# A change to a kernel

A Trainium2 kernel in raw Bass. Each change is traced through the code before it is run; then its result is given, and at the end why.

## The inputs

From the reference program:

~~~python
D_MODEL = 1024
BATCH = 1
SEQ = 256
DEPTH = 2
N_A_LAYERS = DEPTH // 2
N_B_LAYERS = DEPTH - N_A_LAYERS
LRU_WIDTH = 1280
LRU_BLOCK = 256
LRU_HEADS = LRU_WIDTH // LRU_BLOCK
CONV_WIDTH = 4
LRU_C = 8.0
N_HEADS = 8
N_KV_HEADS = 4
HEAD_DIM = 128
KV_GROUP = N_HEADS // N_KV_HEADS
MOBA_BLOCK = 256
MOBA_TOPK = 3
Q_CHUNK = 16
REL_BUCKETS = 32
REL_MAX_DIST = 128
D_FF = -(-8 * D_MODEL // (3 * 256)) * 256
RMS_EPS = 1e-6
NEG_INF = -1e30
PLE_DIM = 256
D_MIX = D_MODEL
MLA_HEADS = 8
MLA_NOPE = 64
MLA_ROPE = 32
MLA_V = 64
Q_LORA = 256
KV_LORA = 128
DIL_HEADS = 8
DIL_HEAD_DIM = 64
DIL_CONFIGS = ((128, 1), (512, 4), (2048, 16))
D_FF_2 = 2816
MACARON = 0.5
ROPE_THETA = 10000.0
EPS = 1e-6
Q_BLOCK = 128
NEG = -1e30
N_NORMS = 8
MLA_WIDTH = MLA_HEADS * MLA_V
DIL_WIDTH = DIL_HEADS * DIL_HEAD_DIM
N_IN = Q_LORA + KV_LORA + MLA_ROPE + 3 * DIL_WIDTH
_drawn_inputs = setup_inputs
def setup_inputs(seed=0):
    out = dict(first_inputs(seed))
    for name, value in second_inputs(seed + 1).items():
        if name != "x":
            out[name + "_2"] = value
    return out
def setup_inputs(seed=0):
    import zlib
    import numpy as np
    out = dict(_drawn_inputs(seed))
    spreads = {}
    factors = {'norm_mix': 8.0,
     'norm_ffn': 6.23,
     'lru_b_gates': 8.0,
     'kv_mod_b': 3.214,
     'kv_norm': 8.0,
     'rel_bias': 3.537,
     'q_norm_2': 8.0,
     'kv_norm_2': 4.403,
     'group_out_norm_2': 3.312}
    for name, (base, spread) in spreads.items():
        noise = np.random.default_rng([zlib.crc32(name.encode()), seed]).standard_normal(out[name].shape)
        drawn = base * np.exp(spread * noise) if base else spread * noise
        out[name] = __import__('jax').numpy.asarray(drawn.astype(out[name].dtype))
    for name, factor in factors.items():
        out[name] = (out[name] * factor).astype(out[name].dtype)
    return out
~~~

## The kernel

This version passes the check below. Parts that the changes do not touch are left out, as marked.

~~~python
import math
from contextlib import ExitStack
import numpy as np
import concourse.bass as bass
from concourse import mybir
F32 = mybir.dt.float32
F32R = mybir.dt.float32r
I32 = mybir.dt.int32
ALU = mybir.AluOpType
ACT = mybir.ActivationFunctionType
P = 128
S = 256
# ... lines 13 to 15 left out
FJ = DFF // 256
LRU = 1280
LCH = LRU // P
LHEADS = 5
HEADS = 8
# ... lines 21 to 33 left out
B_LOUT = B_GATE + 3
B_FFN0 = B_LOUT + 5
# ... lines 36 to 47 left out
RING = 3
MOD_GROUPS = 7
MOD_RING = 4
MOD_HALF = DINNER // 2
G_MIX0, G_A0, G_B0, G_KV, G_MIX1, G_A1, G_B1 = range(MOD_GROUPS)
N_MIX0 = 0
L_QLAT, L_KVLAT, L_GDIL, L_GMLA = range(4)
NORM_CHUNKS = [CH] + [2, 1, 4, 4] * LAYERS2
A_MIX0, A_FFN0, A_KV, A_MIX1, A_FFN1 = range(5)
# ... lines 57 to 60 left out
U_LRU, U_FFN0, U_MOBA, U_FFN1 = range(4)
# ... lines 62 to 94 left out
def build(nc, stream, mods, x_t, x_d, rows_d, cols_d, onehot, rb_t, masks, pos, p_t, out):
    scratch = nc.dram_tensor("bias_rows", (HEADS, P, 512), F32, kind="Internal").ap()
    with ExitStack() as ctx:
        def sb(name, shape, dt=F32):
            return ctx.enter_context(nc.sbuf_tensor(name, shape, dt))
        def sem(name):
            return ctx.enter_context(nc.semaphore(name))
        bank = [ctx.enter_context(nc.psum_tensor(f"bank{i}", [P, 512], F32)) for i in range(8)]
        raw = sb("raw", [P, RING, DINNER])
        w_hi = sb("w_hi", [P, RING, DINNER], F32R)
        w_lo = sb("w_lo", [P, RING, DINNER], F32R)
        x = sb("x", [P, 2, D])
        x_in = x[:, :, :].rearrange("p t d -> p (t d)").rearrange("p (c s) -> p c s", c=CH)
        a_hi = sb("a_hi", [P, LCH, S], F32R)
        a_lo = sb("a_lo", [P, LCH, S], F32R)
        hid_hi = sb("hid_hi", [P, 2, 2, S], F32R)
        hid_lo = sb("hid_lo", [P, 2, 2, S], F32R)
        sq = sb("sq", [P, CH, S])
# ... lines 113 to 116 left out
        grow = sb("grow", [P, D])
        stat = sb("stat", [P, 48])
        diag = sb("diag", [P, 2, P])
        ones = sb("ones", [P, P])
# ... lines 121 to 125 left out
        lam = sb("lam", [P, 8, LCH])
        shared = sb("shared", [P, 4 * 2048])
        mod_raw = shared[:, 0:4096].rearrange("p (r n) -> p r n", r=2)
        mod_acc = shared[:, 4096:8192].rearrange("p (r n) -> p r n", r=2)
# ... lines 130 to 137 left out
        def area(at, *shape):
            n = int(np.prod(shape))
            v = work[:, at:at + n]
            if len(shape) == 2:
                v = v.rearrange("p (a b) -> p a b", a=shape[0])
            elif len(shape) == 3:
                v = v.rearrange("p (a b c) -> p a b c", a=shape[0], b=shape[1])
            return v
        y_br = area(0, LCH, S)
        xc = area(2560, LCH, S)
        r_g = area(5120, LCH, S)
# ... lines 149 to 154 stand in the diff
        f_one = area(4096, 2, D)
        affine = area(0, CH, S)
        spare = area(0, 4, 512)
        fin_row = area(2048, D)
        ple_g = area(2048, 2, D)
        gate_s = area(0, 2, 512)
        hid = area(1024, 2, 512)
        q_a = area(0, CH, S)
# ... lines 163 to 187 left out
        xp_all = sb("xp", [P, 4 * (S + 3)])
        xp = xp_all[:, :].rearrange("p (b c s) -> p b c s", b=2, c=2)
        rope_r = xp_all[:, 0:4 * S].rearrange("p (k s) -> p k s", k=4)
        eps = sb("eps", [P, 1])
        warm = sb("warm", [P, 1])
        rb_sb = sb("rb_sb", [32, HEADS])
        def col(name, k):
            return cols[:, COL_AT[name] + k:COL_AT[name] + k + 1]
        def modcol(g, k):
# ... lines 197 to 203 stand in the diff
        s_out = sem("out_stored")
        hi_ready, lo_ready, slab_done = sem("hi_ready"), sem("lo_ready"), sem("slab_done")
# ... lines 206 to 212 left out
        grow_landed, gate_row_done, grow_ready = sem("gate_row_landed"), sem("gate_row_made"), sem("gate_row_ready")
        x_landed, fin_landed = sem("x_tokens_landed"), sem("final_row_landed")
        mod_cols = sem("mod_columns_made")
# ... lines 216 to 219 left out
        silu_done, hid_done, hh_ready, hl_ready = sem("silu_done"), sem("hid_done"), sem("hid_hi_ready"), sem("hid_lo_ready")
# ... lines 221 to 223 left out
        row_mm, row_ev = sem("bias_row_made"), sem("bias_row_copied")
        cs_ready = sem("cs_ready")
# ... lines 226 to 244 stand in the diff
        xbr_ready, conv_step, conv_done, y_ready = sem("xbr_copied"), sem("conv_step"), sem("conv_done"), sem("gelu_ready")
# ... lines 246 to 252 stand in the diff
        tr_done, pt_done, pv_done, o_done, oh_done = sem("probs_turned"), sem("probs_t_done"), sem("pv_done"), sem("o_done"), sem("o_hi_done")
        rows_zero, swap_ready = sem("rows_zeroed"), sem("halves_exchanged")
# ... lines 255 to 303 left out
        def _(pool):
            def mod_half(u):
                return mods[u // 2][:, u % 2 * MOD_HALF:(u % 2 + 1) * MOD_HALF]
# ... lines 307 to 315 left out
            nc.gpsimd.memset(ones[:, :], 1.0).then_inc(const_ready, 1)
            for u in range(2 * MOD_RING, 5 * MOD_RING):
                slot, _ = mod_slot(u)
                pool.wait_ge(mod_step, u - 2 * MOD_RING + 1)
                pool.dma_start(mod_slots[slot], mod_half(u)).then_inc(mod_landed[slot], 16)
            def mod_loads(lo, hi):
                with pool.Fori(lo // MOD_RING, hi // MOD_RING) as i:
                    for r in range(MOD_RING):
                        src = mods[bass.ds(i * 2 + r // 2, 1)].rearrange("a p n -> p (a n)")[:, r % 2 * MOD_HALF:(r % 2 + 1) * MOD_HALF]
# ... lines 325 to 362 stand in the diff
            pool.wait_ge(gate_row_done, 4)
            pool.dma_start(mask, masks.rearrange("k p s -> p k s")).then_inc(s_late, 16)
# ... lines 365 to 371 left out
            for l in range(LAYERS2):
# ... lines 373 to 375 left out
                for h in range(4):
                    r = slice(32 * rope_slot(h), 32 * rope_slot(h) + 32)
                    ins = nc.gpsimd.tensor_tensor(out=(k_odd if h % 2 else k_even)[r, h // 2::2, :], in0=kr[r, :].unsqueeze(1).to_broadcast([32, 2, S]),
# ... lines 379 to 381 left out
                for h in range(4):
                    r = slice(32 * rope_slot(h), 32 * rope_slot(h) + 32)
                    ins = nc.gpsimd.tensor_tensor(out=q_mla[r, h::4, :], in0=rt_q[r, 0:2, :], in1=rt_q[r, 2:4, :], op=ALU.add)
# ... lines 385 to 390 left out
        def _(pe):
# ... lines 392 to 430 left out
            def turn_piece(src, ready, p, free=None):
# ... lines 432 to 435 left out
                for c in range(4 * h, 4 * h + 4):
                    mm = pe.transpose(bank[4 + c // 2][:, (c % 2) * S + t * P:(c % 2) * S + (t + 1) * P],
                                      src[:, t, c * P:(c + 1) * P], ident[:, :])
                    if t == 1 and c % 2:
                        mm.then_inc(turned, 1)
# ... lines 441 to 445 left out
            def mean_row(v):
                pe.wait_ge(diag_ready, rows_made(v))
# ... lines 448 to 457 stand in the diff
                at, total = norm_at(n), NORM_CHUNKS[n]
                done = before(NORM_CHUNKS, n)
                for c in range(total):
                    pe.wait_ge(sq_ready, done + c + 1)
                    mm = pe.matmul(bank[stat_bank(n)][:, 0:S], ones[:, :], sq[:, at + c, :], start=(c == 0), stop=(c == total - 1))
                mm.then_inc(stat_ready, 1)
            def keep_warm(n, b=1):
                for _ in range(n):
                    pe.matmul(bank[b][:, 0:P], ones[:, :], ident[:, :], start=True, stop=True)
            def slab_pair(slots, outs, chunk_ready):
                for c in range(CH):
                    pe.wait_ge(nl_ready, chunk_ready + c + 1)
                    for slot, out in zip(slots, outs):
                        for m in range(2):
                            mm = product(out[:, m * S:(m + 1) * S], *weights(slot, c * 256 + m * P, P), a_hi[:, c, :], a_lo[:, c, :],
                                         start=(c == 0 and m == 0), stop=(c == CH - 1))
# ... lines 474 to 487 stand in the diff
                    for k, out in enumerate((bank[par], bank[2 + par])):
                        pe.wait_ge(lo_ready, ready + k)
                        if j is not None:
                            pe.wait_ge(hid_done, j + (f0 - 1))
                        feature_slab(slot + k, out, chunk_ready if k == 0 else None).then_inc(slab_done, 1)
                def down(j, ready, slot, par, first=False, last=False):
                    pe.wait_ge(lo_ready, ready)
                    pe.wait_ge(hl_ready, j + (f0 + 1))
                    sums_slab(slot, hid_hi[:, par], hid_lo[:, par], first, last).then_inc(slab_done, 1)
                pe.wait_ge(lo_ready, b + 2)
# ... lines 498 to 505 stand in the diff
                        group(2 * k + (2 + h), 6 * k + (b + 6 + 3 * h), b + 5 + 3 * h, None, h)
                        down(2 * k + (1 + h), 6 * k + (b + 8 + 3 * h), b + 7 + 3 * h, (1 + h) % 2)
# ... lines 508 to 513 stand in the diff
                def score(k):
                    if k >= 2:
                        pe.wait_ge(sc_done, heads[k] - 1)
                    for t in range(2):
                        out = bank[k % 2][:, 0:P] if t == 0 else bank[k % 2][:, P:384]
                        parts = qk(k, t)
                        for i, (lhs, rhs) in enumerate(parts):
                            mm = pe.matmul(out, lhs, rhs, start=(t == 0 and i == 0), stop=(i == len(parts) - 1), skip_group_check=True)
                    mm.then_inc(qk_done, 1)
                def turn(k):
# ... lines 524 to 527 left out
                    for t in range(3):
                        mm = pe.transpose(bank[2 + k % 2][:, t * P:(t + 1) * P], pr[:, t * P:(t + 1) * P], ident[:, :])
# ... lines 530 to 572 left out
            for hd in range(LHEADS):
# ... lines 574 to 577 left out
                for k in range(2):
# ... lines 579 to 581 left out
                    for c in range(2):
                        for m in range(2):
                            mm = product(bank[b][:, m * S:(m + 1) * S], *weights(s, (hd % 2) * 1024 + c * 512 + k * 256 + m * P, P),
# ... lines 585 to 591 stand in the diff
            keep_warm(12, 3)
            for i in range(LHEADS):
                need_slab(B_LOUT + i)
                pe.wait_ge(zl_ready, i + 1)
                sums_slab(B_LOUT + i, a_hi[:, 2 * i:2 * i + 2], a_lo[:, 2 * i:2 * i + 2], i == 0, i == LHEADS - 1).then_inc(slab_done, 1)
# ... lines 597 to 601 left out
            pe.wait_ge(grow_ready, 2)
            mod_reduce(G_B0, 3, range(8))
            turn_normed(U_LRU)
            def second_row(g):
# ... lines 606 to 612 stand in the diff
            slab_pair((B_KV, B_KV + 1), (bank[0], bank[1]), before(APPLY_CHUNKS, A_KV))
            mod_reduce(G_MIX1, 3)
            for i in range(2, 4):
                need_slab(B_KV + i)
                if i == 3:
                    pe.wait_ge(modc_ready, G_MIX1 + 1)
# ... lines 619 to 767 left out
        def _(act):
            made = [0]
            def split_to(n):
                for s in range(made[0], min(n, SLABS)):
                    act.wait_ge(landed[s % RING], 16 * (s // RING + 1))
                    if s >= RING:
                        act.wait_ge(slab_done, s - RING + 1)
                    act.copy(w_hi[:, s % RING, :], raw[:, s % RING, :]).then_inc(hi_ready, 1)
                made[0] = max(made[0], min(n, SLABS))
# ... lines 777 to 912 left out
            act.activation(lam[:, 0, :], lam_c, ACT.Abs).then_inc(lam_act, 1)
            act.wait_ge(lam_act, 1)
            act.activation(lam[:, 1, :], lam[:, 0, :], ACT.Exp, scale=-1.0).then_inc(lam_act, 1)
# ... lines 916 to 918 left out
            for h in range(HEADS):
                act.wait_ge(row_mm, h + 1)
                act.copy(bias_rows[:, h, :], bank[h % 2][:, :]).then_inc(row_ev, 1)
            rsqrt(N_MIX0, D)
# ... lines 923 to 936 stand in the diff
                act.copy(xp[:, i % 2, :, 3:S + 3], sums[:, :].rearrange("p (c s) -> p c s", c=2))
                for m in range(2):
                    c = 2 * i + m
                    ins = act.activation(xc[:, c, :], sums[:, m * S:(m + 1) * S], ACT.Identity,
                                         scale=col("conv_w", 3 * LCH + c), bias=col("conv_b", c))
# ... lines 942 to 949 left out
            act.wait_ge(slab_done, B_GATE)
            for hd in range(LHEADS):
# ... lines 952 to 958 stand in the diff
                    else:
                        act.wait_ge(gate_done, 2 * hd + k + 1 - sum(h < hd for h in GATE_ENDS))
                    for m in range(2):
                        c = 2 * hd + m
# ... lines 963 to 985 stand in the diff
            ffn(0, B_FFN0)
            split_to(B_KV + 2)
            x_norm(U_FFN0, A_KV, lambda c: scale1[:, 2 * CH + c:2 * CH + c + 1], lambda c: modcol(G_KV, c))
# ... lines 989 to 1001 left out
            def queries(i):
                act.wait_ge(slab_done, B_Q + i + 1)
                act.activation(q_a[:, 2 * i:2 * i + 2, :], bank[i][:, :].rearrange("p (c s) -> p c s", c=2), ACT.Copy,
                               scale=P ** -0.5).then_inc(qkv_act, 1)
# ... lines 1006 to 1052 left out
            for l in range(LAYERS2):
# ... lines 1054 to 1159 left out
                for i in range(4):
# ... lines 1161 to 1163 left out
                    for t in range(2):
                        ins = act.activation(gate_s[:, i % 2, t * S:(t + 1) * S], bank[4 + i][:, t * S:(t + 1) * S], ACT.Sigmoid,
                                             scale=pre_r[:, t:t + 1])
# ... lines 1167 to 1172 left out
        def _(dve):
            made = [0]
# ... lines 1175 to 1216 stand in the diff
                                         in1=cols[:, gain:gain + CH], op0=ALU.add, op1=ALU.mult).then_inc(scale_ready, 1)
            def root(n, features):
# ... lines 1219 to 1221 left out
                dve.scalar_tensor_tensor(out=nwt[:, :], in0=bank[stat_bank(n)][:, 0:S], scalar=EPS * features, in1=nwt[:, :],
                                         op0=ALU.add, op1=ALU.mult).then_inc(newton, 1)
                dve.wait_ge(newton, 2 * n + 2)
                dve.scalar_tensor_tensor(out=rstd[:, n % 2, :], in0=nwt[:, :], scalar=1.5, in1=rs0[:, :], op0=ALU.add, op1=ALU.mult).then_inc(rstd_ready, 1)
# ... lines 1226 to 1304 left out
            def normed(ap, n, src, gain, hi, lo, shift=None, at=0, ahead=1):
                a0, m = before(APPLY_CHUNKS, ap), APPLY_CHUNKS[ap]
                def low(c):
                    dve.wait_ge(nh_ready, a0 + c + 1)
                    if shift is None:
                        ins = dve.tensor_tensor(lo(c), sq[:, at + c, :], hi(c).bitcast(F32), ALU.subtract)
                    else:
                        ins = dve.scalar_tensor_tensor(out=lo(c), in0=sq[:, at + c, :], scalar=shift(c), in1=hi(c).bitcast(F32),
                                                       op0=ALU.add, op1=ALU.subtract)
                    ins.then_inc(nl_ready, 1)
# ... lines 1315 to 1354 left out
            def ffn(i, b):
# ... lines 1356 to 1372 left out
                def hidden(j, par, up, first=False):
                    if i >= 2:
# ... lines 1375 to 1380 left out
                        dve.tensor_tensor(hid[:, par, :], hid[:, par, :], gate_s[:, par, :], ALU.mult).then_inc(hid_done, 1)
# ... lines 1382 to 1384 left out
                    dve.tensor_tensor(hid[:, par, :], bank[2 + par][:, :], gate_s[:, par, :], ALU.mult).then_inc(hid_done, 1)
                def hidden_lo(j, par):
                    dve.wait_ge(hh_ready, j + (f0 + 1))
                    dve.tensor_tensor(hid_lo[:, par].rearrange("p c s -> p (c s)"), hid[:, par, :],
                                      hid_hi[:, par].rearrange("p c s -> p (c s)").bitcast(F32), ALU.subtract).then_inc(hl_ready, 1)
                def low(count, slot):
# ... lines 1391 to 1398 stand in the diff
                angle(0)
                early(0)
# ... lines 1401 to 1418 left out
                with dve.Fori(0, (FJ - 3) // 2) as k:
                    for h in range(2):
# ... lines 1421 to 1427 left out
                        if i == 0:
                            for m, gr in enumerate((G_KV, G_MIX1)):
                                for v in range(2):
                                    u = s0 + 4 * h + 2 * m + v
                                    slot, landings = mod_slot(u)
# ... lines 1433 to 1435 left out
                                    dve.scalar_tensor_tensor(out=acc, in0=mod_slots[slot], scalar=cs[:, bass.ds(2 * k + h, 1)],
                                                             in1=acc, op0=ALU.mult, op1=ALU.add).then_inc(mod_step, 1)
                if i == 0:
                    steps[0] += 32
                made[0] = b + 3 * (FJ - 2) + 5
                j = FJ - 1
# ... lines 1442 to 1444 left out
                if i == 0:
                    mod(G_A1, 6)
# ... lines 1447 to 1452 stand in the diff
            dve.tensor_copy(rbb[0:32, :, :], rb_sb[:, :].unsqueeze(2).to_broadcast([32, HEADS, P])).then_inc(rbb_ready, 1)
            dve.memset(rbb[32:33, :, :], 1.0).then_inc(rbb_ready, 1)
# ... lines 1455 to 1457 left out
            def lam_link(ins):
                lam_n[0] += 1
                ins.then_inc(lam_dve, 1)
                dve.wait_ge(lam_dve, lam_n[0])
# ... lines 1462 to 1464 left out
            lam_link(dve.tensor_tensor(s1, u, s2, ALU.mult))
            lam_link(dve.tensor_tensor(s2, s1, s1, ALU.mult))
            lam_link(dve.tensor_scalar(v, s2, 1.0 / ATANH_LAST, None, ALU.mult))
            for d in range(ATANH_LAST - 2, 1, -2):
                lam_link(dve.scalar_tensor_tensor(out=v, in0=v, scalar=1.0 / d, in1=s2, op0=ALU.add, op1=ALU.mult))
            lam_link(dve.scalar_tensor_tensor(out=v, in0=v, scalar=1.0, in1=s1, op0=ALU.add, op1=ALU.mult))
            at = COL_AT["lambda"]
# ... lines 1472 to 1477 stand in the diff
                mod(G_MIX0, kc)
            root(N_MIX0, D)
            split_to(1)
            mod_columns(G_MIX0, 7)
            scale_of(0, G_MIX0, CH, COL_AT["norm_mix"])
            split_to(2)
# ... lines 1484 to 1489 stand in the diff
                for k in range(3):
                    for m in range(2):
                        c = 2 * i + m
                        if k:
                            dve.wait_ge(conv_step, conv_count(i, k - 1, m))
                        ins = dve.scalar_tensor_tensor(out=xc[:, c, :], in0=xp[:, i % 2, m, k:k + S], scalar=col("conv_w", k * LCH + c),
# ... lines 1496 to 1565 stand in the diff
            mod_columns(G_KV, 1)
            scale_of(2, G_KV, CH, COL_AT["kv_norm"])
            affine_low(A_KV)
            split_to(B_KV + 3)
            mod_columns(G_MIX1, 3)
            scale_of(3, G_MIX1, CH, COL_AT["norm_mix"] + CH)
# ... lines 1572 to 1664 left out
            def rope_dilated(dst, g, sums, scale, taken, swaps):
# ... lines 1666 to 1674 left out
                for m in range(2):
                    r = slice(64 * m, 64 * m + 64)
                    ins = dve.tensor_tensor(dst[r, 4 * g + m:4 * g + 4:2, :], rt[r, 0:2, :], rt[r, 2:4, :], ALU.add)
                ins.then_inc(qkv_dve, 1)
            for l in range(LAYERS2):
# ... lines 1680 to 1775 left out
                for i in range(4):
# ... lines 1777 to 1782 left out
                    for t in range(2):
                        ins = dve.tensor_tensor(ple_g[:, t, cut], f_tok[:, t, cut], grow[:, cut], ALU.mult)
# ... lines 1785 to 1801 left out
def affine_at(ap):
    return CH * (ap - A_FFN0)
# ... lines 1804 to 1818 stand in the diff
NORM_STEP = 10
OUT_ORDER = (2, 3, 0, 1)
# ... lines 1821 to 1824 left out
def stream_slabs(a):
    win = a["lru_w_in"][0]
    for at in (LRU, 0):
# ... lines 1828 to 1839 left out
    for l in range(LAYERS2):
# ... lines 1841 to 1854 left out
        pairs = q[:, slots, 64:]
# ... lines 1856 to 1858 left out
        yield from (out[i] for i in OUT_ORDER)
# ... lines 1860 to 1867 left out
def ffn_slabs(gate, up, down):
    d = list(tall(down))
    for j in range(FJ):
        yield wide(gate[:, 256 * j:256 * (j + 1)])
        yield wide(up[:, 256 * j:256 * (j + 1)])
        if j:
            yield d[j - 1]
    yield d[FJ - 1]
# ... lines 1876 to 1883 stand in the diff
    inv_m = (10000.0 ** (-np.arange(0, 32, 2, dtype=np.float32) / np.float32(32))).astype(np.float32)
    inv_d = (10000.0 ** (-np.arange(0, 64, 2, dtype=np.float32) / np.float32(64))).astype(np.float32)
    parts = {
# ... lines 1887 to 1891 left out
        "inv_mla": np.tile(inv_m, 8)[:, None], "inv_dil": np.tile(inv_d, 4)[:, None],
        "sign_mla": np.tile(np.repeat(np.array([-1.0, 1.0], np.float32), 16), 4)[:, None],
        "sign_dil": np.tile(np.repeat(np.array([-1.0, 1.0], np.float32), 32), 2)[:, None],
# ... lines 1895 to 1897 left out
    return np.ascontiguousarray(np.concatenate([parts[n] for n, _ in COLS], axis=1))
# ... lines 1899 to 1954 left out
~~~

## The check

Each version is built for the chip and then run in the instruction-level simulator with its race detector on. The run must end, and the outputs must be finite and agree with the reference within bounds. A version can fail by a data race, a semaphore race, a deadlock, NaN or inf, wrong values, a read of memory that it has not written, or a refusal by the build. The simulator fills memory that was never written with NaN and refuses most reads of bytes that still belong to an earlier tile. The race detector takes semaphore waits and drains, with what follows from them, as order. Queue order serves between TensorE's matmuls and transposes, except in the row-tile case below; on another engine it does not order a compute instruction's write after an earlier compute instruction's read, whatever the distance. It also counts as data races, when nothing orders them, two engines on one PSUM bank and 32-partition quadrant, reads included; two matmuls from different row tiles of one tiling mode into one bank and quadrant; and two Pool instructions in which different Q7 cores both read or both write the same 16 partitions, the cores being counted from each operand's start partition. A wait on an engine's compute instruction covers its earlier compute instructions. Most reads of SBUF or PSUM bytes last written under another tensor's name are refused, padding included.

## Change 1, to the kernel above

~~~diff
--- before.py
+++ after.py
@@ -149,6 +149,7 @@
         i_g = area(7680, LCH, S)
         mod_more = area(0, 2, 2048)
         mod_third = area(6400, 2048)
+        mod_fourth = area(8448, 2048)
         rbb = area(5120, HEADS, P)
         bias_rows = area(6144, HEADS, 512)
         onehot_sb = area(10240, 512)
@@ -197,7 +198,7 @@
             return modc[:, 16 * g + k:16 * g + k + 1]
         s_cols, s_x, s_rb, s_oh = sem("cols_landed"), sem("x_landed"), sem("rb_landed"), sem("onehot_landed")
         landed = [sem(f"slab_landed{r}") for r in range(RING)]
-        mod_landed = [sem(f"mod_landed{r}") for r in range(2 * MOD_RING + len(MOD_AHEAD))]
+        mod_landed = [sem(f"mod_landed{r}") for r in range(2 * MOD_RING)]
         s_late = sem("late_landed")
         s_rows = sem("bias_rows_stored")
         s_bias = sem("bias_landed")
@@ -226,19 +227,11 @@
         mod_step, modc_ready = sem("mod_step"), sem("modc_ready")
         acc_zero = sem("acc_zero")
         mod_slots = [v[:, r, h * MOD_HALF:(h + 1) * MOD_HALF] for v in (mod_raw, mod_more) for r in range(2) for h in range(2)]
-        mod_slots += [sq[:, 4:8, :].rearrange("p c s -> p (c s)"), xp_all[:, 0:MOD_HALF]]
         def mod_slot(u):
             n = MOD_RING
-            if u in MOD_AHEAD:
-                return 2 * n + MOD_AHEAD.index(u), 1
-            return (u % (2 * n), u // (2 * n) + 1) if u < 4 * n else (u % n, u // n - 1 - sum(v < u and v % n == u % n for v in MOD_AHEAD))
-        def slot_user(u):
-            v = u - MOD_RING
-            while v in MOD_AHEAD:
-                v -= MOD_RING
-            return v
+            return (u % (2 * n), u // (2 * n) + 1) if u < 4 * n else (u % n, u // n - 1)
         def mod_sums(g):
-            return mod_third if g == G_A1 else mod_acc[:, g % 2, :]
+            return {G_A1: mod_third, G_MIX1: mod_fourth}[g] if g in (G_A1, G_MIX1) else mod_acc[:, g % 2, :]
         scale_ready = sem("scale_ready")
         lam_act, lam_dve = sem("lambda_act"), sem("lambda_dve")
         pad_zero = sem("pad_zero")
@@ -246,7 +239,7 @@
         xch_ready, xcl_ready = sem("conv_hi_ready"), sem("conv_lo_ready")
         gate_done, gates_ready = sem("gates_made"), sem("gates_ready")
         bi_ready, decay_ready = sem("gated_input_ready"), sem("decay_ready")
-        mult2_step, mult2_ready, mult_ready = sem("mult2_step"), sem("mult2_ready"), sem("mult_ready")
+        mult2_ready, mult_ready, decay_step = sem("mult2_ready"), sem("mult_ready"), sem("decay_step")
         scan_step, z_ready, zh_ready, zl_ready = sem("scan_step"), sem("z_ready"), sem("z_hi_ready"), sem("z_lo_ready")
         qkv_act, qkv_dve, rope_step = sem("qkv_copied_act"), sem("qkv_copied_dve"), sem("rope_step")
         qk_done, sc_done, exp_done, rs_done, pn_done = sem("qk_done"), sem("scores_done"), sem("exp_done"), sem("rsum_done"), sem("probs_done")
@@ -325,38 +318,19 @@
                         used = pool.snap(i * MOD_RING + (r - MOD_RING + 1))
                         pool.wait_ge(mod_step, used)
                         pool.dma_start(mod_slots[r], src).then_inc(mod_landed[r], 16)
-            def mod_load(*halves):
-                for u in halves:
-                    slot, _ = mod_slot(u)
-                    if u not in MOD_AHEAD:
-                        pool.wait_ge(mod_step, slot_user(u) + 1)
-                    pool.dma_start(mod_slots[slot], mod_half(u)).then_inc(mod_landed[slot], 16)
-            def low(s):
-                pool.wait_ge(lo_ready, s)
-                pool.wait_ge(hi_ready, s + 1)
-                nc.gpsimd.tensor_tensor(out=w_lo[:, s % RING, :], in0=raw[:, s % RING, :], in1=w_hi[:, s % RING, :].bitcast(F32),
-                                        op=ALU.subtract).then_inc(lo_ready, 1)
             def row_load(n):
                 if n:
                     pool.wait_ge(f_ready, 4 * n)
                 pool.dma_start(grow[:, :], rows_d[n:n + 1, :].to_broadcast([P, D])).then_inc(grow_landed, 16)
             row_load(0)
-            mod_loads(5 * MOD_RING, 8 * MOD_RING)
-            mod_load(32, 33)
-            pool.wait_ge(conv_done, 5)
-            mod_load(*MOD_AHEAD)
-            low(POOL_LOW[0])
-            mod_load(38, 39)
-            low(POOL_LOW[1])
-            mod_load(36, 37, 40, 41)
-            low(POOL_LOW[2])
-            mod_load(*range(42, 48))
+            mod_loads(5 * MOD_RING, MOD_LAST[G_B0, 0] + MOD_RING)
             row_load(U_FFN0)
-            mod_load(*range(48, 56))
-            for g in (G_KV, G_MIX1):
-                pool.wait_ge(gate_row_done, g - 2)
-                nc.gpsimd.memset(mod_sums(g), 0.0).then_inc(acc_zero, 1)
-            mod_loads(16 * G_KV + 2 * MOD_RING, 16 * G_B1 + MOD_RING)
+            mod_loads(MOD_LAST[G_B0, 0] + MOD_RING, 14 * MOD_RING)
+            pool.wait_ge(gate_row_done, 1)
+            nc.gpsimd.memset(mod_sums(G_KV), 0.0).then_inc(acc_zero, 1)
+            pool.wait_ge(zl_ready, LHEADS)
+            nc.gpsimd.memset(mod_sums(G_MIX1), 0.0).then_inc(acc_zero, 1)
+            mod_loads(14 * MOD_RING, 16 * G_B1 + MOD_RING)
             row_load(U_MOBA)
             mod_loads(16 * G_B1 + MOD_RING, 16 * MOD_GROUPS)
             row_load(U_FFN1)
@@ -448,10 +422,11 @@
                 for t in range(2):
                     mm = pe.matmul(bank[4][:, t * P:(t + 1) * P], ones[:, :], diag[:, t, :], start=True, stop=True)
                 mm.then_inc(row_mm_done, 1)
-            def gate_row(g, half, b):
+            def gate_row(g, half, b, step=1):
+                pe.wait_ge(mod_step, MOD_LAST[g, half])
                 for q in range(2):
                     at = 1024 * half + 512 * q
-                    mm = pe.matmul(bank[b + q][:, :], ones[:, :], mod_sums(g)[:, at:at + 512], start=True, stop=True)
+                    mm = pe.matmul(bank[b + step * q][:, :], ones[:, :], mod_sums(g)[:, at:at + 512], start=True, stop=True)
                 mm.then_inc(gate_row_done, 1)
                 return mm
             def norm_stat(n):
@@ -474,14 +449,14 @@
                         if c == CH - 1:
                             mm.then_inc(slab_done, 1)
             def mod_reduce(g, b, columns=range(16)):
-                pe.wait_ge(mod_step, MOD_LAST[g])
+                pe.wait_ge(mod_step, max(MOD_LAST[g, m // 8] for m in columns))
                 for m in columns:
                     n = min(P, 512 - m * 32)
                     mm = pe.matmul(bank[b][:, m * 32:m * 32 + n], mod_sums(g)[:, m * P:(m + 1) * P], ones[:, 0:n],
                                    start=True, stop=True)
                 mm.then_inc(mod_cols, 1)
                 return mm
-            def ffn(i, b, ap, between):
+            def ffn(i, b, ap, between, at_end=None):
                 f0 = FJ * i
                 def group(j, ready, slot, chunk_ready=None, j_par=None):
                     par = j_par
@@ -498,8 +473,8 @@
                 slab_pair((b, b + 1), (bank[0], bank[2]), before(APPLY_CHUNKS, ap))
                 between()
                 group(None, b + 3, b + 2, None, 1)
-                if i < 2:
-                    pe.wait_ge(grow_ready, 2 * (2 * i + 2))
+                if i == 1:
+                    pe.wait_ge(grow_ready, 8)
                 down(0, b + 5, b + 4, 0, first=True)
                 with pe.Fori(0, (FJ - 3) // 2) as k:
                     for h in range(2):
@@ -508,6 +483,8 @@
                 j = FJ - 1
                 group(j, b + 3 * j, b + 3 * j - 1, None, j % 2)
                 down(j - 1, b + 3 * j + 2, b + 3 * j + 1, (j - 1) % 2)
+                if at_end is not None:
+                    at_end()
                 down(j, b + 3 * j + 3, b + 3 * j + 2, j % 2, last=True)
             def attention(heads, qk, pv, at={}):
                 n = len(heads)
@@ -585,7 +562,6 @@
                                          a_hi[:, 2 * hd + c, :], a_lo[:, 2 * hd + c, :], start=(c == 0 and m == 0), stop=(c == 1))
                     mm.then_inc(slab_done if k == 1 and hd in GATE_ENDS else gate_done, 1)
             pe.wait_ge(gates_ready, 2 * LHEADS)
-            pe.wait_ge(decay_ready, 3)
             keep_warm(16)
             mod_reduce(G_A0, 2, range(8, 16))
             gate_row(G_A0, 0, 0)
@@ -606,7 +582,10 @@
                 def emit():
                     gate_row(g, 1, 4)
                 return emit
-            ffn(0, B_FFN0, A_FFN0, second_row(G_B0))
+            def last_row():
+                pe.wait_ge(hid_done, FJ - 1)
+                gate_row(G_B0, 1, 1, 2)
+            ffn(0, B_FFN0, A_FFN0, lambda: None, last_row)
             mod_reduce(G_KV, 1)
             turn_normed(U_FFN0, b=2)
             need_slab(B_KV + 1)
@@ -923,14 +902,13 @@
             split_to(RING)
             normed_hi(A_MIX0, a_out, lambda c: modcol(G_MIX0, c))
             act.dma_start(x[:, :, :], x_d.rearrange("(t p) d -> p t d", p=P)).then_inc(x_landed, 16)
+            act.wait_ge(row_ev, HEADS)
+            act.dma_start(scratch.rearrange("h p s -> p h s"), bias_rows).then_inc(s_rows, 16)
             for i in range(5):
                 s = B_WIN + i
                 act.wait_ge(slab_done, s + 1)
                 if i == 0:
                     act.wait_ge(pad_zero, 1)
-                if i == 2:
-                    act.wait_ge(row_ev, HEADS)
-                    act.dma_start(scratch.rearrange("h p s -> p h s"), bias_rows).then_inc(s_rows, 16)
                 if i >= 2:
                     act.wait_ge(conv_done, i - 1)
                 sums = bank[i % 4]
@@ -952,7 +930,7 @@
                 act.wait_ge(conv_done, hd + 1)
                 act.copy(a_hi[:, 2 * hd:2 * hd + 2, :], xc[:, 2 * hd:2 * hd + 2, :]).then_inc(xch_ready, 1)
             act.wait_ge(s_rows, 16)
-            for hd in range(LHEADS):
+            def gates(hd):
                 for k, dst in enumerate((r_g, i_g)):
                     if k == 1 and hd in GATE_ENDS:
                         act.wait_ge(slab_done, B_GATE + hd // 2 + 1)
@@ -963,23 +941,48 @@
                         ins = act.activation(dst[:, c, :], bank[(2 * hd + k) % 4][:, m * S:(m + 1) * S], ACT.Sigmoid,
                                              bias=col("b_gates", k * LCH + c))
                     ins.then_inc(gates_ready, 1)
-                if hd in (2, 3):
-                    split_to(B_LOUT + hd - 1)
-            for hd in range(LHEADS):
+            def decay(hd):
                 act.wait_ge(bi_ready, hd + 1)
-                h2 = slice(2 * hd, 2 * hd + 2)
-                act.activation(xc[:, h2, :], r_g[:, h2, :], ACT.Exp, scale=-1.0)
-                act.activation(r_g[:, h2, :], r_g[:, h2, :], ACT.Tanh).then_inc(decay_ready, 1)
-            for hd in range(LHEADS):
+                for c in (2 * hd, 2 * hd + 1):
+                    ins = act.activation(xc[:, c, :], r_g[:, c, :], ACT.Exp, scale=lam[:, 6, c:c + 1])
+                ins.then_inc(decay_step, 1)
+                for c in (2 * hd, 2 * hd + 1):
+                    act.activation(r_g[:, c, :], r_g[:, c, :], ACT.Tanh, scale=lam[:, 7, c:c + 1])
+                act.wait_ge(decay_step, hd + 1)
+                if hd >= 2:
+                    act.wait_ge(mult2_ready, hd - 1)
+                act.activation(sq[:, 2 * (hd % 2):2 * (hd % 2) + 2, :], xc[:, 2 * hd:2 * hd + 2, :], ACT.Square).then_inc(decay_ready, 1)
+            def root_of(hd):
                 act.wait_ge(mult2_ready, hd + 1)
                 v = r_g[:, 2 * hd:2 * hd + 2, :]
                 act.activation(v, v, ACT.Sqrt).then_inc(mult_ready, 1)
-            split_to(B_LOUT + 3)
-            for hd in range(LHEADS):
+            def z_high(hd):
                 act.wait_ge(z_ready, hd + 1)
                 act.copy(a_hi[:, 2 * hd:2 * hd + 2, :], i_g[:, 2 * hd:2 * hd + 2, :]).then_inc(zh_ready, 1)
-                if hd in (2, 3):
-                    split_to(B_LOUT + hd + 2)
+            gates(0)
+            gates(1)
+            split_to(B_LOUT + 1)
+            gates(2)
+            gates(3)
+            split_to(B_LOUT + 2)
+            gates(4)
+            decay(0)
+            decay(1)
+            root_of(0)
+            root_of(1)
+            split_to(B_LOUT + 3)
+            decay(2)
+            z_high(0)
+            decay(3)
+            z_high(1)
+            decay(4)
+            for hd in (2, 3, 4):
+                root_of(hd)
+            z_high(2)
+            split_to(B_LOUT + 4)
+            z_high(3)
+            split_to(B_LOUT + 5)
+            z_high(4)
             split_to(B_FFN0 + 2)
             x_norm(U_LRU, A_FFN0, lambda c: scale1[:, CH + c:CH + c + 1], lambda c: modcol(G_A0, CH + c))
             split_to(B_FFN0 + 3)
@@ -1175,42 +1178,42 @@
             trig = [0]
             def split_to(n):
                 for s in range(made[0], min(n, SLABS)):
-                    if s in POOL_LOW:
-                        continue
-                    if s - 1 in POOL_LOW:
-                        dve.wait_ge(lo_ready, s)
                     dve.wait_ge(hi_ready, s + 1)
                     dve.tensor_tensor(w_lo[:, s % RING, :], raw[:, s % RING, :], w_hi[:, s % RING, :].bitcast(F32),
                                       ALU.subtract).then_inc(lo_ready, 1)
                 made[0] = max(made[0], min(n, SLABS))
             steps = [0]
-            def mod(g, kc):
-                if kc == 0 and g in SUMS_BEFORE:
-                    kind, n = SUMS_BEFORE[g]
-                    dve.wait_ge(gate_row_done if kind else mod_cols, n)
-                for h in range(2):
+            def mod_half(n=1):
+                for _ in range(n):
                     u = steps[0]
+                    g, kc, h = MOD_ORDER[u]
+                    if kc == 0 and g in SUMS_BEFORE:
+                        kind, done = SUMS_BEFORE[g]
+                        dve.wait_ge(gate_row_done if kind else mod_cols, done)
                     slot, landings = mod_slot(u)
                     dve.wait_ge(mod_landed[slot], 16 * landings)
                     acc = mod_sums(g)[:, h * MOD_HALF:(h + 1) * MOD_HALF]
                     if kc == 0:
                         ins = dve.tensor_scalar(acc, mod_slots[slot], cs[:, 0:1], None, ALU.mult)
                     else:
-                        dve.wait_ge(mod_step, u - 1)
+                        dve.wait_ge(mod_step, mod_before(u))
                         ins = dve.scalar_tensor_tensor(out=acc, in0=mod_slots[slot], scalar=cs[:, kc:kc + 1], in1=acc,
                                                        op0=ALU.mult, op1=ALU.add)
                     ins.then_inc(mod_step, 1)
                     steps[0] += 1
+            def mod(g, kc):
+                assert MOD_ORDER[steps[0]] == (g, kc, 0)
+                mod_half(2)
             def mod_columns(g, b, lo=0, hi=16):
                 dve.wait_ge(mod_cols, g + 1)
                 at = COL_AT["mod_b"] + 16 * g
                 dve.tensor_tensor(modc[:, 16 * g + lo:16 * g + hi], bank[b][:, 32 * lo:32 * hi:32], cols[:, at + lo:at + hi],
                                   ALU.add).then_inc(modc_ready, 1)
-            def gate_row_in(u, b):
+            def gate_row_in(u, b, step=1):
                 dve.wait_ge(grow_landed, 16 * (u + 1))
                 dve.wait_ge(gate_row_done, u + 1)
                 for q in range(2):
-                    dve.tensor_tensor(grow[:, 512 * q:512 * q + 512], bank[b + q][:, :], grow[:, 512 * q:512 * q + 512], ALU.add).then_inc(grow_ready, 1)
+                    dve.tensor_tensor(grow[:, 512 * q:512 * q + 512], bank[b + step * q][:, :], grow[:, 512 * q:512 * q + 512], ALU.add).then_inc(grow_ready, 1)
             def scale_of(k, g, at, gain):
                 dve.wait_ge(modc_ready, g + 1)
                 dve.scalar_tensor_tensor(out=scale1[:, CH * k:CH * k + CH], in0=modc[:, 16 * g + at:16 * g + at + CH], scalar=1.0,
@@ -1391,8 +1394,10 @@
                     dve.wait_ge(hi_ready, count)
                     dve.tensor_tensor(w_lo[:, slot, :], raw[:, slot, :], w_hi[:, slot, :].bitcast(F32), ALU.subtract).then_inc(lo_ready, 1)
                 split_to(b + 4)
-                if i < 2:
-                    gate_row_in(2 * i + 1, 4)
+                if i == 0:
+                    mod_half(4)
+                if i == 1:
+                    gate_row_in(U_FFN1, 4)
                 gate(0, 0, b + 1, True)
                 hidden(0, 0, b + 2, True)
                 split_to(b + 5)
@@ -1447,6 +1452,7 @@
                 split_to(b + 3 * j + 4)
                 hidden_lo(j, j % 2)
                 if i == 0:
+                    gate_row_in(U_FFN0, 1, 2)
                     mod(G_A1, 7)
                 split_to(b + 3 * j + 5)
             dve.wait_ge(s_rb, 16)
@@ -1472,6 +1478,7 @@
             lam_link(dve.tensor_scalar(lam[:, 5, :], cols[:, at:at + LCH], -1.0, 0.0, ALU.mult, ALU.max))
             lam_link(dve.scalar_tensor_tensor(out=v, in0=v, scalar=2.0, in1=lam[:, 5, :], op0=ALU.mult, op1=ALU.add))
             lam_link(dve.tensor_scalar(lam[:, 7, :], v, 8.0, None, ALU.mult))
+            lam_link(dve.tensor_scalar(lam[:, 6, :], v, -8.0, None, ALU.mult))
             assert lam_n[0] == LAM_STEPS
             dve.wait_ge(cs_ready, 1)
             for kc in range(8):
@@ -1484,6 +1491,7 @@
             dve.wait_ge(scale_ready, 1)
             normed(A_MIX0, N_MIX0, x_src, lambda c: scale1[:, c:c + 1], a_h, a_l, lambda c: modcol(G_MIX0, c))
             split_to(RING)
+            mod_half(4)
             for i in range(5):
                 s = B_WIN + i
                 dve.wait_ge(xbr_ready, i + 1)
@@ -1496,70 +1504,85 @@
                                                        in1=xc[:, c, :], op0=ALU.mult, op1=ALU.add)
                         ins.then_inc(conv_done if (k, m) == (2, 1) else conv_step, 1)
                 split_to(s + 4)
-                if i % 2:
-                    mod(G_A0, i // 2)
+                mod_half()
             for i in range(5):
                 split_to(B_WIN + 8 + i)
                 if i < 4:
-                    mod(G_A0, 2 + i)
+                    mod_half(2 + (i + 1) % 2)
             for hd in range(LHEADS):
                 dve.wait_ge(xch_ready, hd + 1)
                 dve.tensor_tensor(a_lo[:, 2 * hd:2 * hd + 2, :], xc[:, 2 * hd:2 * hd + 2, :], a_hi[:, 2 * hd:2 * hd + 2, :].bitcast(F32),
                                   ALU.subtract).then_inc(xcl_ready, 1)
             split_to(B_GATE + 3)
-            mod(G_A0, 6)
-            for hd in range(LHEADS):
+            mod_half(2)
+            def gated(hd):
                 h2 = slice(2 * hd, 2 * hd + 2)
                 dve.wait_ge(gates_ready, 2 * hd + 2)
-                for c in (2 * hd, 2 * hd + 1):
-                    dve.tensor_scalar(r_g[:, c, :], r_g[:, c, :], lam[:, 7, c:c + 1], None, ALU.mult)
                 dve.tensor_tensor(i_g[:, h2, :], i_g[:, h2, :], xc[:, h2, :], ALU.mult).then_inc(bi_ready, 1)
-                if hd == 1:
-                    split_to(B_LOUT + 1)
-            for hd in range(LHEADS):
-                h2, tmp = slice(2 * hd, 2 * hd + 2), sq[:, 2 * (hd % 2):2 * (hd % 2) + 2, :]
+            def mult2(hd):
+                h2 = slice(2 * hd, 2 * hd + 2)
                 dve.wait_ge(decay_ready, hd + 1)
-                dve.tensor_tensor(tmp, xc[:, h2, :], xc[:, h2, :], ALU.mult).then_inc(mult2_step, 1)
-                dve.wait_ge(mult2_step, hd + 1)
-                dve.scalar_tensor_tensor(out=r_g[:, h2, :], in0=tmp, scalar=1.0, in1=r_g[:, h2, :], op0=ALU.add, op1=ALU.mult).then_inc(mult2_ready, 1)
-                if hd == 2:
-                    mod(G_A0, 7)
-            def z_low(hd):
-                h2 = slice(2 * hd, 2 * hd + 2)
-                dve.wait_ge(zh_ready, hd + 1)
-                dve.tensor_tensor(a_lo[:, h2, :], i_g[:, h2, :], a_hi[:, h2, :].bitcast(F32), ALU.subtract).then_inc(zl_ready, 1)
-            for hd in range(LHEADS):
+                dve.scalar_tensor_tensor(out=r_g[:, h2, :], in0=sq[:, 2 * (hd % 2):2 * (hd % 2) + 2, :], scalar=1.0, in1=r_g[:, h2, :],
+                                         op0=ALU.add, op1=ALU.mult).then_inc(mult2_ready, 1)
+            def drive(hd):
                 h2 = slice(2 * hd, 2 * hd + 2)
                 dve.wait_ge(mult_ready, hd + 1)
                 dve.tensor_tensor(i_g[:, h2, :], i_g[:, h2, :], r_g[:, h2, :], ALU.mult).then_inc(scan_step, 1)
+            def scan(hd):
+                h2 = slice(2 * hd, 2 * hd + 2)
                 dve.wait_ge(scan_step, 2 * hd + 1)
                 for c in (2 * hd, 2 * hd + 1):
                     ins = dve.tensor_tensor_scan(r_g[:, c, :], xc[:, c, :], i_g[:, c, :], 0.0, ALU.mult, ALU.add)
                 ins.then_inc(scan_step, 1)
                 dve.wait_ge(scan_step, 2 * hd + 2)
                 dve.tensor_tensor(i_g[:, h2, :], r_g[:, h2, :], y_br[:, h2, :], ALU.mult).then_inc(z_ready, 1)
-                if hd == 0:
-                    z_low(0)
-                elif hd > 1:
-                    z_low(hd - 1)
-                if 0 < hd < 4:
-                    mod(G_B0, hd - 1)
-            z_low(LHEADS - 1)
-            mod(G_B0, 3)
+            def z_low(hd):
+                h2 = slice(2 * hd, 2 * hd + 2)
+                dve.wait_ge(zh_ready, hd + 1)
+                dve.tensor_tensor(a_lo[:, h2, :], i_g[:, h2, :], a_hi[:, h2, :].bitcast(F32), ALU.subtract).then_inc(zl_ready, 1)
+            gated(0)
+            gated(1)
+            split_to(B_LOUT + 1)
+            gated(2)
+            gated(3)
+            split_to(B_LOUT + 2)
+            mod_half()
+            gated(4)
+            mod_half()
+            mult2(0)
+            mult2(1)
+            drive(0)
+            scan(0)
+            mod_half()
+            z_low(0)
+            drive(1)
+            scan(1)
+            split_to(B_LOUT + 3)
+            mult2(2)
+            z_low(1)
+            mult2(3)
+            mult2(4)
+            drive(2)
+            scan(2)
+            drive(3)
+            z_low(2)
+            scan(3)
+            split_to(B_LOUT + 4)
+            drive(4)
+            z_low(3)
+            scan(4)
             split_to(B_LOUT + 5)
+            z_low(4)
             mod_columns(G_A0, 2, 8, 16)
             gate_row_in(U_LRU, 0)
-            mod(G_B0, 4)
-            mod(G_B0, 5)
-            split_to(B_FFN0 + 1)
-            mod(G_B0, 6)
-            mod(G_B0, 7)
+            assert steps[0] == MOD_LAST[G_B0, 0], steps
             split_to(B_FFN0 + 2)
             add_gated(U_LRU, B_LOUT + 4)
             mod_columns(G_B0, 3, 0, 8)
             scale_of(1, G_B0, 0, COL_AT["norm_ffn"])
             affine_low(A_FFN0)
             split_to(B_FFN0 + 3)
+            mod_half(4)
             ffn(0, B_FFN0)
             split_to(B_KV + 2)
             add_gated(U_FFN0, B_FFN0 + 3 * FJ - 1)
@@ -1804,15 +1827,19 @@
 def rope_slot(h):
     return (2, 0, 3, 1)[h % 4]
 SUMS_BEFORE = {G_B0: (0, 1), G_KV: (1, 1), G_MIX1: (1, 2), G_B1: (0, 5)}
-MOD_AHEAD = [34, 35]
-POOL_LOW = [B_LOUT + i for i in range(1, 4)]
 GATE_ENDS = (1, 3, 4)
 ATANH_LAST = 17
-LAM_STEPS = 5 + (ATANH_LAST - 3) // 2 + 4
+LAM_STEPS = 5 + (ATANH_LAST - 3) // 2 + 5
 TRIG_AT = [9, 16, 24, 31]
-MOD_ORDER = ([(g, k) for g in (G_MIX0, G_A0, G_B0) for k in range(8)] + [(G_A1, k) for k in range(6)]
-             + [(g, k) for k in range(8) for g in (G_KV, G_MIX1)] + [(G_A1, k) for k in range(6, 8)] + [(G_B1, k) for k in range(8)])
-MOD_LAST = [2 * max(i for i, (h, _) in enumerate(MOD_ORDER) if h == g) + 2 for g in range(MOD_GROUPS)]
+def both(*pairs):
+    return [(g, k, h) for g, k in pairs for h in range(2)]
+MOD_ORDER = (both(*((g, k) for g in (G_MIX0, G_A0) for k in range(8))) + [(G_B0, k, h) for h in range(2) for k in range(8)]
+             + both(*((G_A1, k) for k in range(6))) + both(*((g, k) for k in range(8) for g in (G_KV, G_MIX1)))
+             + both(*((G_A1, k) for k in range(6, 8))) + both(*((G_B1, k) for k in range(8))))
+MOD_LAST = {(g, h): max(i for i, (v, _, w) in enumerate(MOD_ORDER) if (v, w) == (g, h)) + 1 for g in range(MOD_GROUPS) for h in range(2)}
+def mod_before(u):
+    g, k, h = MOD_ORDER[u]
+    return max(i for i in range(u) if MOD_ORDER[i][0] == g and MOD_ORDER[i][2] == h) + 1
 UP2 = 6
 KEY_STEPS, ROPE_STEPS = 10, 14
 WARM_BEFORE, WARM_AFTER = 10, 24
@@ -1876,8 +1903,8 @@
 def mod_slabs(a):
     m, kv = a["mod_w"], a["kv_mod_w"]
     groups = [m[0][:, 0:2048], m[0][:, 2048:4096], m[0][:, 4096:6144], kv, m[1][:, 0:2048], m[1][:, 2048:4096], m[1][:, 4096:6144]]
-    for g, k in MOD_ORDER:
-        yield groups[g][P * k:P * (k + 1)]
+    for u in range(0, len(MOD_ORDER), 2):
+        yield np.concatenate([groups[g][P * k:P * (k + 1), MOD_HALF * h:MOD_HALF * (h + 1)] for g, k, h in MOD_ORDER[u:u + 2]], axis=1)
 def columns(a):
     def cut(v):
         return v.reshape(-1, P).T
~~~

### Trace

1. Hunks in order.
 - New view mod_fourth = area(8448, 2048) of work; mod_landed shrinks to 8 semaphores; mod_slots drops sq[4:8] and xp; mod_slot simplified; mod_sums sends G_MIX1 to mod_fourth.
 - mult2_step becomes decay_step.
 - Pool: w_lo work and hand-ordered loads go, mod_loads ranges come; the G_MIX1 memset waits zl_ready 5.
 - PE: gate_row waits mod_step and takes a step; mod_reduce waits by half; the ffn grow_ready wait is only for i == 1; at_end added; the decay_ready wait before keep_warm(16) goes.
 - ACT: scratch store moved earlier; gate/decay/root/z_high schedule rewritten, Square into sq[0:4].
 - DVE: split_to does every slab; mod by halves; lam[:, 6] made; recurrence reordered.
 - Constants: LAM_STEPS, MOD_ORDER, MOD_LAST, mod_before, mod_slabs.

2. MOD_ORDER length. G_MIX0 0..15, G_A0 16..31, G_B0 half 0 at 32..39, half 1 at 40..47, G_A1 48..59, KV/MIX1 60..91, G_A1 92..95, G_B1 96..111. The total is 112 = 16*7. mod_slabs pairs entries u, u+1, giving 56 rows, and mod_half(u) reads mods[u//2] half u%2, which agrees. MOD_LAST[G_B0, 0] = 40 and [G_B0, 1] = 48.

3. DVE count. mod(G_MIX0) for 8 gives 16. mod_half(4) gives 20; five in the conv loop give 25; then 2+(i+1)%2 for i = 0..3 is 3+2+3+2 = 10, giving 35; mod_half(2) gives 37; three singles give 40. The assert holds at 40. mod_half(4) before ffn gives 44, and mod_half(4) inside ffn gives 48. G_A1 then begins at 48, kc 0, h 0, so the assert inside mod passes if the hidden lines call mod(G_A1, 0..5) as before. Before the change G_B0 ended at 48 as well.

4. Fori in ffn: u = s0+4h+2m+v. Entry 60+4k+2m+v is (k, KV or MIX1, v), so the order fits. The hidden wait there uses mod_step distances unchanged by the diff, since entries from 48 on keep their place. The hidden lines choose the accumulator; whether they use mod_sums(gr) is not printed, though `acc` for a static gr is natural.

5. Loads. Pool loads u up to 19, then mod_loads(20, 44), mod_loads(44, 56), memsets, mod_loads(56, 100), mod_loads(100, 112). Each divides by 4. Fori loads u = 4i+r into slot r and waits mod_step >= u-3. Slots for u >= 16 are u%4 with landings u//4-1: u = 16 gives 3, after two loads (u = 0, 8) of slot 0. That fits. u = 4..7 use slots 4..7, and 12..15 again, landings 2.

6. Is a deadlock possible in Pool order? row_load(U_FFN0), n = 1, waits f_ready 4 after u = 43 is loaded. DVE consumes up to u = 39 before add_gated(U_LRU), which raises f_ready; 40..43 are then taken before ffn and 44..47 inside it. Loads 44..55 follow the row_load, so they can arrive. The loads through 43 wait mod_step 40, met before add_gated. Closed.

7. Memsets. G_KV waits gate_row_done 1, then clears mod_acc[:, 1]. KV index 3 has parity 1, shared with G_A0 index 1. Gate row 1 is G_A0's, and it follows mod_reduce(G_A0) on PE, so A0's sums are read. The earlier form waited g-2 = 1 too. G_MIX1 now goes to work 8448..10496 after zl_ready 5. That range overlaps i_g (7680..10240), bias_rows/onehot (6144..10752) and mod_third (6400..8448), which only abuts it. The final read of i_g is z_low(4), which raises zl_ready; z_high's read is before it. Bias rows were stored long before (s_rows is awaited by ACT before gates). onehot is read by PE for row_mm; row_ev 8 precedes s_rows.

8. The other users of work 8448..10496 while G_MIX1 lives, from memset to mod_reduce(G_MIX1), after ffn 0. After KV, mod_reduce(G_MIX1) sits in the K/V phase; MOBA areas there are in left-out lines. q_a is 0..2048. Areas for K, V, mask and bias at 8448 and up are unseen. `pool.dma_start(mask, ...)` waits gate_row_done 4, and gate rows are A0, B0, then MIX1 or A1; gate 4 follows them.

9. mod_acc parity for G_B0 (2, parity 0): G_MIX1 formerly shared parity 0 and waited gate_row_done 2. SUMS_BEFORE[G_B0] = (0, 1) waits mod_cols 1, G_MIX0's reduce. G_B0 half 1 at u = 40, kc == 0, waits the same. G_B1 (6, parity 0) waits mod_cols 5, the value for G_MIX1 in the order MIX0, A0, B0, KV, MIX1; G_B0's last read by last_row is earlier. Closed.

10. At u = 60 G_MIX1 accumulates with acc_zero; the SUMS_BEFORE entry (1, 2) applies only in mod_half for kc 0, which KV and MIX1 take through the Fori with memset. gate_row(G_B0, 1) comes at the end of ffn 0, and KV and MIX1 no longer depend on it. mod_before(92), G_A1 kc 6 h 0, is index of kc 5 h 0 = 58, +1 = 59. For G_B0 kc 1 h 0, u = 33, it waits 33, the previous instruction, correct.

11. last_row: PE waits hid_done FJ-1 = 10 (D_FF 2816, FJ 11), then writes banks 1 and 3. Which banks are free? group(j = 10) has par 0, writing banks 0 and 2; group(9) used banks 1 and 3, read by silu and hidden(9). hid_done 10 covers hidden(9)'s bank 3 read and, through silu_done, ACT's bank 1 read. DVE then reads banks 1 and 3 in gate_row_in(U_FFN0, 1, 2), waiting gate_row_done 2. mod_reduce(G_KV, 1) writes bank 1 afterwards; DVE reads bank 1 q = 0 for grow_ready. PE's need: no printed grow_ready wait between `last_row` and it, and turn_normed follows. The KV reduce needs mod_step MOD_LAST[G_KV, 1] = 90, raised before gate_row_in on DVE. So is PE's bank 1 write ordered after that DVE read?

12. After last_row PE runs down(j, b+3j+3, ..., last): it waits lo_ready b+33+... and hl_ready j+1. DVE order: split_to(b+3j+4), hidden_lo(j), gate_row_in, mod(G_A1, 7), split_to(b+3j+5). down(10) waits lo_ready b+3j+3, raised before gate_row_in, and hl_ready 11, from hidden_lo, also before it. So neither wait covers the bank 1 read. mod_reduce(G_KV, 1) writes bank 1 with `pe.wait_ge(mod_step, 90)`, also earlier.

13. Does anything else lie between? `ffn(0, ...)` is followed directly by `mod_reduce(G_KV, 1)` in the diff context, with no omitted line. Inside down, sums_slab is a left-out body, taking only slot, operands and first/last; it takes no grow_ready. The removed `pe.wait_ge(grow_ready, 2 * (2 * i + 2))` for i = 0 was the cover for the earlier row's banks 4 and 5. PE's two 512-column gate_row matmuls, then the down matmuls, then the reduce: DVE's read is likely long finished in time, yet the detector accepts only waits and drains. DVE's read of bank 1 and PE's write of bank 1 stand unordered.

14. Recurrence. Square writes sq pairs; mult2(0), (1) precede their reuse by the mult2_ready wait hd-1. Exp of xc follows bi_ready; decay_step guards the read; Tanh on r_g is in decay_ready. ACT order decay 0, 1, root 0, 1, decay 2, z_high 0... DVE: drive 0, scan 0, z_low 0 needs zh_ready 1, after ACT's split_to(B_LOUT+3) and decay(2), whose needs are bi_ready 3 and mult2_ready 1. Slab B_LOUT+2's w_hi slot needs a gate slab done, not DVE's later work. No cycle. lam_n rises with LAM_STEPS; lam[:, 6] is free in the printed lines. The sq use overlaps nothing printed.

15. The ranking: the bank 1 pair in steps 11 to 13 is unordered on every schedule by the printed waits. No earlier deadlock, assert or value fault appears; the work-region overlap stays unseen. A data race on PSUM bank 1 is the forecast.

Verdict before the run: it fails with a data race (chance of passing: 28 in 100).

### Result

The version failed with a data race.

~~~text
PsumBankConflict: PSUM bank conflict (core 0): PE WRITE(bank1) and the earlier DVE READ(bank1) both use PSUM bank 1, partitions 0-31, and nothing orders them: the earlier instruction is DVE instruction #315 and engine PE is only synchronized with DVE instructions through #314.
Prior Instruction I-11101 : DVE TensorTensor wait:S[gate_row_made]>=2 out=[dt.float32@grow_set:[[1024, 128], [1, 512]]] in=[dt.float32@bank1_set:[[512, 128], [1, 512]], dt.float32@grow_set:[[1024, 128], [1, 512]]] op=AluOpType.add  update:S[gate_row_ready]++1
Current Instruction I-1978 :  PE Matmult wait:S[mod_step]>=90 out=[dt.float32@bank1_set:[[512, 128], [1, 128]]] in=[dt.float32@ones_set:[[128, 128], [1, 128]], dt.float32@shared_set+6144:[[8192, 128], [1, 128]]] start_tensor_calc=True stop_tensor_calc=True tile_size=(128, 128) tile_position=(0, 0) 
~~~

## Trying a fix

Steps 11 to 13 found it. DVE #315, the q = 0 add of `gate_row_in(U_FFN0, 1, 2)`, reads bank 1; PE's `mod_reduce(G_KV, 1)` writes it with only `mod_step` >= 90. `grow_ready` 4 must come before that write; bank 3, reused by `mod_reduce(G_MIX1, 3)`, is covered too.

~~~diff
--- before.py
+++ after.py
@@ -587,4 +587,5 @@
                 gate_row(G_B0, 1, 1, 2)
             ffn(0, B_FFN0, A_FFN0, lambda: None, last_row)
+            pe.wait_ge(grow_ready, 4)
             mod_reduce(G_KV, 1)
             turn_normed(U_FFN0, b=2)
~~~

Each `gate_row_in` adds 2 to `grow_ready`, so 4 covers the reads of banks 1 and 3. DVE needs `gate_row_done` 2, signalled by `last_row` before the new wait, and a row load that waits for the earlier `f_ready` 4, so no cycle appears. The next increment follows a later PE row, so the count does not race. The main risk is a hidden fault, such as an unseen user of `work` under `mod_fourth`. Chance of passing: 77 in 100.

The patched version passed the check.

The run confirms that `pe.wait_ge(grow_ready, 4)` closes the reported race and brings no deadlock; the patched version was not run on a chip. It cures the fault, since PE now waits for both adds of the row. It keeps the new banks and the late row, and gives up only the overlap of these adds with `mod_reduce(G_KV, 1)` and PE's later work. No other printed place needs mending.

## Why change 1 failed

Two engines on one PSUM bank and quadrant need an order between them, reads included; the message and the Trainium skill's PSUM page both rest on this rule. Before the change the row lay in banks 4 and 5, and PE waited `grow_ready` 4 before `down(0`. The change kept that wait only for `i == 1`.

On a chip such a collision could raise a hardware error or give wrong values; no chip run is shown.

The trace in hindsight. The forecast was right, and steps 11 to 13 decided it. The message prints the pair and the wait that they named.

One detail is false. Step 10 has G_MIX1 accumulate at u = 60, but `MOD_ORDER` puts G_KV at 60 and 61 and G_MIX1 first at 62, as step 4's formula gives. The forecast does not rest on it.

Step 13 rested on the left-out body of `sums_slab`; the message, with PE synchronized only through #314, settles that it holds no covering wait. Its "likely long finished in time" is a guess that no run shows. Step 8 left the later users of `mod_fourth` unseen, and step 4 the accumulator choice; the patched version passes with both unchanged, which settles them for the check.

To carry over. When a change moves a PE result to other PSUM banks and drops or moves PE's wait on the reader, find the next PE write to each new bank and check that PE, at that write or before it, waits for something raised by that read or by a later compute instruction or drain of the reading engine, directly or through other waits. A wait raised before the read gives no cover.
